# A change to a kernel

A Trainium2 kernel in Tile for eight cores. Each change is traced through the code before it is run; then its result is given, and at the end why.

## The inputs

From the reference program:

~~~python
D_MODEL = 1024
BATCH = 1
SEQ = 1024
DEPTH = 1
DA_HEADS = 4
DA_QK_DIM = 64
DA_V_DIM = 2 * DA_QK_DIM
DA_QK_WIDTH = DA_HEADS * 2 * DA_QK_DIM
DA_WIDTH = DA_HEADS * DA_V_DIM
DN_HEADS = 4
DN_K_DIM = 128
DN_V_DIM = 128
DN_WIDTH = DN_HEADS * DN_V_DIM
DN_QKV_WIDTH = DN_HEADS * (2 * DN_K_DIM + DN_V_DIM)
CONV_WIDTH = 4
CHUNK = 64
MIX_WIDTH = DA_WIDTH + DN_WIDTH
D_FF = 4 * D_MODEL
Q_BLOCK = 128
EPS = 1e-6
IN_WIDTH = 2 * DA_QK_WIDTH + DA_WIDTH + DN_QKV_WIDTH + DN_WIDTH + 2 * DN_HEADS
SPLIT_1 = DA_QK_WIDTH
SPLIT_2 = SPLIT_1 + DA_QK_WIDTH
SPLIT_3 = SPLIT_2 + DA_WIDTH
SPLIT_4 = SPLIT_3 + DN_QKV_WIDTH
SPLIT_5 = SPLIT_4 + DN_WIDTH
SPLIT_6 = SPLIT_5 + DN_HEADS
kernel_name = "hymba_diffattn_gdn_sqrelu"
_drawn_inputs = setup_float32
def setup_float32(seed: int = 0) -> dict:
    key = jax.random.key(0)
    ks = jax.random.split(key, 20)
    f32 = jnp.float32
    nrm = lambda k, shape, s: jax.random.normal(k, shape, f32) * s
    dt = jnp.exp(jax.random.uniform(ks[12], (DEPTH, DN_HEADS), f32, math.log(1e-3), math.log(1e-1)))
    return {
        "x": jax.random.normal(ks[0], (BATCH, SEQ, D_MODEL), f32),
        "norm1_w": 1.0 + nrm(ks[1], (DEPTH, D_MODEL), 0.02),
        "w_in": nrm(ks[2], (DEPTH, D_MODEL, IN_WIDTH), D_MODEL ** -0.5),
        "lambda_q1": nrm(ks[3], (DEPTH, DA_QK_DIM), 0.1),
        "lambda_k1": nrm(ks[4], (DEPTH, DA_QK_DIM), 0.1),
        "lambda_q2": nrm(ks[5], (DEPTH, DA_QK_DIM), 0.1),
        "lambda_k2": nrm(ks[6], (DEPTH, DA_QK_DIM), 0.1),
        "q_norm_w": 1.0 + nrm(ks[7], (DEPTH, DA_QK_DIM), 0.02),
        "k_norm_w": 1.0 + nrm(ks[8], (DEPTH, DA_QK_DIM), 0.02),
        "da_out_norm_w": 1.0 + nrm(ks[9], (DEPTH, DA_V_DIM), 0.02),
        "conv_w": nrm(ks[10], (DEPTH, CONV_WIDTH, DN_QKV_WIDTH), CONV_WIDTH ** -0.5),
        "A_log": jnp.log(jax.random.uniform(ks[11], (DEPTH, DN_HEADS), f32, 1.0, 16.0)),
        "dt_bias": dt + jnp.log(-jnp.expm1(-dt)),
        "dn_out_norm_w": 1.0 + nrm(ks[13], (DEPTH, DN_V_DIM), 0.02),
        "w_out": nrm(ks[14], (DEPTH, MIX_WIDTH, D_MODEL), MIX_WIDTH ** -0.5),
        "norm2_w": 1.0 + nrm(ks[15], (DEPTH, D_MODEL), 0.02),
        "w_up": nrm(ks[16], (DEPTH, D_MODEL, D_FF), D_MODEL ** -0.5),
        "w_down": nrm(ks[17], (DEPTH, D_FF, D_MODEL), D_FF ** -0.5),
    }
def setup_float32(seed=0):
    import zlib
    import numpy as np
    out = dict(_drawn_inputs(seed))
    spreads = {}
    factors = {'lambda_q1': 4.156,
     'lambda_k1': 3.019,
     'lambda_q2': 8.0,
     'q_norm_w': 5.334,
     'k_norm_w': 5.876,
     'da_out_norm_w': 5.063,
     'dn_out_norm_w': 7.342,
     'norm2_w': 3.504}
    for name, (base, spread) in spreads.items():
        noise = np.random.default_rng([zlib.crc32(name.encode()), seed]).standard_normal(out[name].shape)
        drawn = base * np.exp(spread * noise) if base else spread * noise
        out[name] = __import__('jax').numpy.asarray(drawn.astype(out[name].dtype))
    for name, factor in factors.items():
        out[name] = (out[name] * factor).astype(out[name].dtype)
    return out
def setup_inputs():
    return {k: jnp.asarray(v).astype(jnp.bfloat16) for k, v in setup_float32(0).items()}
~~~

## The kernel

This version passes the check below. Parts that the changes do not touch are left out, as marked.

~~~python
import numpy as np
import ml_dtypes
from concourse import mybir
import concourse.bass as bass
BF = mybir.dt.bfloat16
F32 = mybir.dt.float32
F16 = mybir.dt.float16
A = mybir.AluOpType
AF = mybir.ActivationFunctionType
X = mybir.AxisListType.X
EPS = 1e-6
NEG = -1e30
NWU = 6
def input_shard_spec():
    return {}
def _consts():
    p = np.arange(128)[:, None]
    f = np.arange(128)[None, :]
    h = {"ident": (p == f)}
    h["m1"] = -((f == p + 1) & (p % 2 == 0)).astype(np.float32)
    for s in (2, 4, 8, 16, 32, 64):
        m = (p // (2 * s) == f // (2 * s)) & (p % (2 * s) < s) & (f % (2 * s) >= s)
# ... lines 23 to 31 left out
def kernel(tc, ins, outs):
    nc = tc.nc
    V, S, G, T = nc.vector, nc.scalar, nc.gpsimd, nc.tensor
    pid = nc.partition_id()
    off = pid * 128 + (pid // 4) * 1024
    hd = pid % 4
    x = ins["x"][0]
    win = ins["w_in"][0]
# ... lines 40 to 42 left out
    with tc.sbuf_pool(name="main", bufs=1) as sb:
# ... lines 44 to 48 left out
        pre = pre_cm.__enter__()
        xo = mid.tile([128, 1024], BF, name="xo")
        nc.sync.dma_start(out=xo[:], in_=x[bass.ds(pid * 128, 128), :])
        chh = mid.tile([128, ch_np.shape[1]], F16, name="chh")
        cht = nc.inline_tensor(ch_np, name="cht")
        cb = mid.tile([128, cb_np.shape[1]], BF, name="cb")
        cbt = nc.inline_tensor(cb_np, name="cbt")
        pa = sb.tile([20, 128], BF, name="pa")
        pb = sb.tile([12, 128], BF, name="pb")
        wab = sb.tile([128, 8, 8], BF, name="wab")
        adt = sb.tile([128, 2, 4], BF, name="adt")
        lamv = pre.tile([128, 4, 64], BF, name="lamv")
        w = pre.tile([128, 8, 3, 128], BF, name="w")
        S.dma_start(out=pa[0:8, :], in_=ins["norm1_w"][0].rearrange("(k p) -> k p", p=128))
        S.dma_start(out=wab[:], in_=win[:, 3584:3592].rearrange("(k p) c -> p k c", p=128))
        S.dma_start(out=adt[:, 0, :], in_=ins["A_log"][0:1, :].to_broadcast([128, 4]))
        S.dma_start(out=adt[:, 1, :], in_=ins["dt_bias"][0:1, :].to_broadcast([128, 4]))
# ... lines 66 to 79 left out
        H = {n: chh[:, i * 128:(i + 1) * 128] for i, n in enumerate(hn)}
        C = {n: cb[:, i * 128:(i + 1) * 128] for i, n in enumerate(bn)}
        ident, identB = H["ident"], C["ident"]
        levels = (2, 4, 8, 16, 32, 64)
        D2 = pre.tile([128, 1024], F16, name="D2")
        E2 = pre.tile([128, 1024], F16, name="E2")
        br = pre.tile([128, 1024], F16, name="br")
        sca = pre.tile([128, 4, 8], F32, name="sca")
        gp = pre.tile([128, 2, 8], BF, name="gp")
        ng = pre.tile([128, 3, 8], F32, name="ng")
        b16 = pre.tile([128, 8], F16, name="b16")
        cwd = pre.tile([128, 12, 128], F16, name="cwd")
        Xf = {s: pre.tile([128, 2, 512], F16, name="Xf%d" % s) for s in levels}
        Ls_ = {s: pre.tile([128, 2, 512], F16, name="Ls%d" % s) for s in levels}
        xob = mid.tile([128, 8, 128], BF, name="xob")
        mine = mid.tile([128, 8, 128], F16, name="mine")
        xq = [pre.tile([128, 8, 2, 128], F16, name="xq%d" % q) for q in range(4)]
        w16 = pre.tile([128, 8, 256], F16, name="w16")
        w16v = pre.tile([128, 8, 128], F16, name="w16v")
        g = pre.tile([128, 8], F32, name="g")
        sp1 = pre.tile([128, 8], F32, name="sp1")
        gc = pre.tile([128, 2, 8], F32, name="gc")
        gown = sb.tile([128, 8], F32, name="gown")
        gall = pre.tile([128, 8, 8], F32, name="gall")
        snd = sb.tile([128, 8, 128], BF, name="snd")
        rcv = sb.tile([128, 8, 128], BF, name="rcv")
        par = sb.tile([128, 20], F32, name="par")
        prb = sb.tile([128, 12], F32, name="prb")
        n1, n2, onw, qkw = par[:, 0:8], prb[:, 0:8], prb[:, 8:10], prb[:, 10:12]
        epsc = sb.tile([128, 2], F32, name="epsc")
        V.memset(epsc[:, 0:1], EPS)
        V.memset(epsc[:, 1:2], 1.0)
        P = pre.tile([128, 3, 1027], F16, name="P")
        V.memset(P[:, :, 0:3], 0.0)
        wz = mid.tile([128, 8, 512], BF, name="wz")
        wo = mid.tile([128, 8, 1024], BF, name="wo")
        wu = mid.tile([128, 8, NWU * 512], BF, name="wu")
        zs = sb.tile([128, 512], F32, name="zs")
        S.preload_act_table_set("natural_log_exp_and_others")
        with tc.sbuf_pool(name="fr", bufs=1) as wk, tc.psum_pool(name="frp", bufs=1) as ps:
            wrm = wk.tile([128, 512], BF, name="wrm")
            V.memset(wrm[:], 0.0)
            wps = ps.tile([128, 512], F32, name="wps", tag="pp", bufs=5)
            def warm(n):
                for _ in range(n):
                    T.matmul(wps[:], wrm[:, 0:128], wrm[:], start=True, stop=True)
# ... lines 126 to 128 left out
            jk = wk.tile([128, 1024], BF, name="jk")
            ss = wk.tile([128, 1], F32, name="ss")
# ... lines 131 to 133 left out
            xs_ = wk.tile([128, 1024], F16, name="xs_")
            V.tensor_scalar(xs_[:], xo[:], ss[:], None, A.mult)
            tp = ps.tile([128, 8, 128], F16, name="tp", tag="xtp", bufs=1)
# ... lines 137 to 143 left out
            pap = ps.tile([128, 20], F32, name="pap", tag="tiny", bufs=1)
            T.matmul(pap[:], pa[:], identB[0:20, 0:20], start=True, stop=True)
            V.tensor_copy(par[:], pap[:])
            wab2 = wk.tile([128, 8, 8], F16, name="wab2")
            V.tensor_tensor(wab2[:], wab[:], n1.unsqueeze(2).to_broadcast([128, 8, 8]), A.mult)
            ab = ps.tile([128, 8], F32, name="ab", tag="tiny", bufs=1)
# ... lines 150 to 153 left out
            def fold(k, c0, c1):
                V.tensor_scalar(w16[:, k, c0:c1], wf[:, k, c0:c1], n1[:, k:k + 1], None, A.mult)
            xs = wk.tile([128, 8], F32, name="xs")
            V.tensor_tensor(xs[:, 0:4], ab[:, 0:4], adt[:, 1, :], A.add)
            V.tensor_scalar(xs[:, 4:8], ab[:, 4:8], -1.0, None, A.mult)
            sp = wk.tile([128, 8], F32, name="sp")
# ... lines 160 to 162 left out
            eA = wk.tile([128, 4], F32, name="eA")
            S.activation(eA[:], adt[:, 0, :], AF.Exp)
            S.preload_act_table_set("exp_and_others")
            V.scalar_tensor_tensor(gown[:], xs[:], 0.0, sp[:], A.max, A.add)
# ... lines 167 to 169 left out
            with tc.collective(replica_groups=groups, shared_outs=[t[:] for t in xq] + [gall[:]], sems=5) as cc:
# ... lines 171 to 177 left out
                G.dma_start(out=cb[:, 128:], in_=cbt[:, 128:])
                G.dma_start(out=w[:, :, 2, :], in_=win[:, bass.ds(off + 1024, 128)].rearrange("(k p) c -> p k c", p=128))
# ... lines 180 to 185 left out
            for t in (4, 5, 6, 7, 0, 1, 2, 3, 8, 9, 10, 11):
                V.tensor_scalar(cwd[:, t, :], ident, par[:, 8 + t:9 + t], 0.5, A.mult, A.mult)
            def xfi(*lv):
                for s in lv:
                    V.tensor_copy(Xf[s][:].rearrange("p b (i f) -> p (b i) f", f=128), ident.unsqueeze(1).to_broadcast([128, 8, 128]))
            xfi(2, 4)
            G.tensor_copy(wz[0:1, 0, 0:2], xq[3][0:1, 0, 0, 0:2])
            nc.sync.dma_start(out=wz[:], in_=win[:, 3072:3584].rearrange("(k p) c -> p k c", p=128))
            for e in range(2):
                nc.sync.dma_start(out=wo[:, 4 * e:4 * e + 4, :], in_=ins["w_out"][0][512 * e:512 * e + 512, :].rearrange("(k p) c -> p k c", p=128))
# ... lines 196 to 200 left out
            for c in jh[1:]:
                pp[c] = ps.tile([128, 512], F32, name="pp", tag="pp", bufs=5)
            def pmm(q, js):
                for (j, hf) in js:
                    for k in range(2):
                        T.matmul(pp[j, hf][:], w16[:, 2 * q + k, j * 128:(j + 1) * 128], xq[q][:, 4 * hf:4 * hf + 4, k, :],
                                 start=(q == 0 and k == 0), stop=(q == 3 and k == 1))
            pmm(0, jh)
            pmm(1, jh)
            V.tensor_copy(g[:], gall[:, :, bass.ds(hd, 1)])
            V.tensor_copy(sp1[:], gall[:, :, bass.ds(hd + 4, 1)])
            V.tensor_copy(gp[:, 0, :], g[:])
            V.tensor_tensor(gp[:, 1, :], g[:], gp[:, 0, :], A.subtract)
            S.activation(sca[:, 0, :], sp1[:], AF.Exp, scale=-1.0)
            V.tensor_copy(b16[:], sca[:, 0, :])
            xfi(8)
            pbp = ps.tile([128, 12], F32, name="pbp", tag="tiny", bufs=1)
# ... lines 218 to 221 left out
            for n, c in enumerate(jh):
# ... lines 223 to 229 left out
        ms_cm.__exit__(None, None, None)
        ms_cm = tc.manual_schedule(engines={mybir.EngineType.Activation, mybir.EngineType.PE, mybir.EngineType.DVE, mybir.EngineType.Pool})
        ms_cm.__enter__()
        def foldv():
            for k in range(8):
                G.tensor_scalar(w16v[:, k, :], w[:, k, 2, :], n1[:, k:k + 1], None, A.mult)
        with tc.If(pid < 4) as cond:
            with tc.sbuf_pool(name="at", bufs=1) as wk, tc.psum_pool(name="atp", bufs=1) as ps:
                def bank(name, dt=F32, w_=512):
                    return ps.tile([128, w_], dt, name=name, tag="bk", bufs=6)
                lt = wk.tile([128, 2, 64], F32, name="lt")
                ls = wk.tile([128, 2], F32, name="ls")
                sgn = wk.tile([128, 2], F32, name="sgn")
                qkf = wk.tile([128, 2], F32, name="qkf")
                qT = wk.tile([128, 1024], F16, name="qT")
                kT = wk.tile([128, 1024], F16, name="kT")
                vt = wk.tile([128, 8, 130], F16, name="vt")
                onz = wk.tile([128, 128], F16, name="onz")
                osq = wk.tile([128, 8], F32, name="osq")
                S.preload_act_table_set("natural_log_exp_and_others")
                G.memset(onz[:], 1.0)
                G.memset(vt[:, :, 128:129], 1.0)
                V.tensor_scalar(qkf[:, 0:1], qkw[:, 0:1], 0.125, None, A.mult)
                V.tensor_copy(qkf[:, 1:2], qkw[:, 1:2])
                pvs = [None, None]
                def vproj(hf, i0, i1):
                    if i0 == 0:
                        pvs[hf] = ps.tile([128, 4, 128], F32, name="pv", tag="o", bufs=2)
                    pv = pvs[hf]
                    for i in range(i0, i1):
                        for k in range(8):
                            T.matmul(pv[:, i, :], xq[k // 2][:, 4 * hf + i, k % 2, :], w16v[:, k, :], start=(k == 0), stop=(k == 7))
                    if i1 == 4:
                        S.copy(vt[:, 4 * hf:4 * hf + 4, 0:128], pv[:])
                nq = {}
                def nsq(j, hf):
                    Pj = P[:, j, 3 + hf * 512:515 + hf * 512]
                    sq = wk.tile([128, 512], BF, name="sq", tag="sq", bufs=4)
                    V.tensor_tensor(sq[:], Pj, Pj, A.mult)
                    nq[j, hf] = sq
                def nss(j):
                    sm = bank("sm")
                    for i in range(8):
                        T.matmul(sm[:, 2 * i:2 * i + 2], nq[j, i // 4][:, (i % 4) * 128:(i % 4 + 1) * 128], C["bones"].rearrange("p (c f) -> p c f", c=2)[:, :, 0], start=True, stop=True)
                    rf = wk.tile([128, 8, 2], F32, name="rf", tag="rf", bufs=2)
                    rr = wk.tile([128, 8, 2], F16, name="rr", tag="rr", bufs=2)
                    S.activation(rf[:].rearrange("p a b -> p (a b)"), sm[:, 0:16], AF.Ln, bias=epsc[:, 0:1], scale=1.0 / 64)
                    S.activation(rr[:].rearrange("p a b -> p (a b)"), rf[:].rearrange("p a b -> p (a b)"), AF.Exp, scale=-0.5)
                    nq[j] = rr
                def nbc(j, hf):
                    nb = bank("nb")
                    for i in range(4):
                        for c in range(2):
                            T.matmul(nb[c * 64:(c + 1) * 64, i * 128:(i + 1) * 128], nq[j][:, 4 * hf + i, c:c + 1].to_broadcast([128, 64]), ident, start=True, stop=True)
                    nq[j, hf, 0] = nb
                def nfin(j, hf, dst):
                    Pj = P[:, j, 3 + hf * 512:515 + hf * 512]
                    V.scalar_tensor_tensor(dst[:, hf * 512:(hf + 1) * 512], Pj, qkf[:, j:j + 1], nq[j, hf, 0][:], A.mult, A.mult)
                cs_ = [slice(0, 64), slice(64, 128)]
                nms, dgs, pts, oss, ocs = {}, {}, {}, {}, {}
                def halves(i):
                    n = (i + 1) * 128
                    return [(b, min(n, b + 512)) for b in range(0, n, 512)]
                def a_half(i, h):
                    b, e = halves(i)[h]
                    n = (i + 1) * 128
                    if h == 0:
                        nms[i] = wk.tile([128, 2, 2], F32, name="nm", tag="nm", bufs=3)
                    sc = [bank("sc") for c in range(2)]
                    for c in range(2):
                        T.matmul(sc[c][:, 0:e - b], qT[cs_[c], i * 128:n], kT[cs_[c], b:e], start=True, stop=e < n)
                    if e == n:
                        for c in range(2):
                            T.matmul(sc[c][:, e - b - 128:e - b], C["ident"], C["causal"], start=False, stop=True)
                    for c in range(2):
                        V.tensor_reduce(nms[i][:, h, c:c + 1], sc[c][:, 0:e - b], X, A.max, negate=True)
                def a_fin(i):
                    nm = nms[i]
                    if len(halves(i)) == 2:
                        V.tensor_tensor(nm[:, 0, :], nm[:, 0, :], nm[:, 1, :], A.min)
                    dg = wk.tile([128, 2, 128], F16, name="dg", tag="dg", bufs=3)
                    for c in range(2):
                        V.tensor_scalar(dg[:, c, :], ident, nm[:, 0, c:c + 1], None, A.mult)
                    dgs[i] = dg
                def b_half(i, h):
                    b, e = halves(i)[h]
                    n = (i + 1) * 128
                    if h == 0:
                        pts[i] = wk.tile([128, 2, 1024], F16, name="pT", tag="pT", bufs=3)
                    st = [bank("st") for c in range(2)]
                    for j in range(b, e, 128):
                        for c in range(2):
                            T.matmul(st[c][:, j - b:j - b + 128], kT[cs_[c], j:j + 128], qT[cs_[c], i * 128:n], start=(j == b), stop=True, skip_group_check=True)
                    if e == n:
                        for c in range(2):
                            T.matmul(st[c][:, i * 128 - b:i * 128 - b + 128], C["ident"], C["mnq"], start=False, stop=True, skip_group_check=True)
                    for c in range(2):
                        T.matmul(st[c][:, 0:e - b].rearrange("p (a f) -> p a f", f=128), onz[:], dgs[i][:, c, :].unsqueeze(1).to_broadcast([128, (e - b) // 128, 128]),
                                 start=False, stop=True, skip_group_check=True)
                    for c in range(2):
                        S.activation(pts[i][:, c, b:e], st[c][:, 0:e - b], AF.Exp)
                def c_p(i):
                    o = ps.tile([128, 2, 256], F32, name="o", tag="o", bufs=2)
                    for c in range(2):
                        for j in range(i + 1):
                            T.matmul(o[:, c, 0:129], pts[i][:, c, j * 128:(j + 1) * 128], vt[:, j, 0:129], start=(j == 0), stop=(j == i))
                    ocs[i] = (o, wk.tile([128, 2], F32, name="li", tag="li", bufs=2))
                def c_l(i):
                    o, li = ocs[i]
                    V.reciprocal(li[:], o[:, :, 128])
                    V.tensor_tensor(li[:], li[:], sgn[:], A.mult)
                def c_t(i):
                    o, li = ocs[i]
                    t1 = wk.tile([128, 128], F32, name="t1", tag="t1", bufs=2)
                    S.activation(t1[:], o[:, 1, 0:128], AF.Copy, scale=li[:, 1:2])
                    ocs[i] = (o, li, t1)
                def c_o(i):
                    o, li, t1 = ocs[i]
                    os_ = wk.tile([128, 128], F32, name="os_", tag="os", bufs=4)
                    V.scalar_tensor_tensor(os_[:], o[:, 0, 0:128], li[:, 0:1], t1[:], A.mult, A.add)
                    oss[i] = os_
                def c_q(i):
                    jk2 = wk.tile([128, 128], F32, name="jk2", tag="jk2", bufs=2)
                    S.activation(jk2[:], oss[i][:], AF.Square, accum_out=osq[:, i:i + 1])
                def c_n(a, b):
                    S.activation(osq[:, a:b + 1], osq[:, a:b + 1], AF.Ln, bias=epsc[:, 0:1], scale=1.0 / 128)
                    S.activation(osq[:, a:b + 1], osq[:, a:b + 1], AF.Exp, scale=-0.5)
                def c_s(a, b):
                    for i in (a, b):
                        V.tensor_scalar(snd[:, i, :], oss[i][:], osq[:, i:i + 1], None, A.mult)
                zb = []
                def z_p(k0, k1):
                    if k0 == 0:
                        zb.append(bank("z"))
                    for k in range(k0, k1):
                        T.matmul(zb[0][:], xob[:, k, :], wz[:, k, :], start=(k == 0), stop=(k == 7))
                foldv()
                nsq(1, 0)
                nsq(1, 1)
                nss(1)
                nsq(0, 0)
                nsq(0, 1)
                nss(0)
                nbc(1, 0)
                nfin(1, 0, kT)
                vproj(0, 0, 2)
                nbc(0, 0)
                nfin(0, 0, qT)
                nbc(1, 1)
                nfin(1, 1, kT)
                nbc(0, 1)
                nfin(0, 1, qT)
                for i in range(2):
                    V.tensor_tensor(lt[:, i, :], lamv[:, 2 * i, :], lamv[:, 2 * i + 1, :], A.mult)
                V.tensor_reduce(ls[:], lt[:], X, A.add)
                S.activation(ls[:], ls[:], AF.Exp)
                a_half(3, 0)
                vproj(0, 2, 4)
                a_fin(3)
# ... lines 389 to 394 left out
                for t in range(1, 10):
                    a = order[t] if t < 8 else None
                    b = order[t - 1] if t < 9 else None
                    c = order[t - 2] if t >= 2 else None
                    if a is not None:
                        a_half(a, 0)
                    if t == 1:
                        vproj(1, 0, 2)
                    if c is not None:
                        c_p(c)
                        c_l(c)
                    if b is not None:
                        b_half(b, 0)
                    if c is not None:
                        c_t(c)
                    if a is not None and len(halves(a)) == 2:
                        a_half(a, 1)
                    if a is not None:
                        a_fin(a)
                    if t == 1:
                        vproj(1, 2, 4)
                    if t in (6, 7, 8):
                        z_p(3 * (t - 6), min(8, 3 * (t - 6) + 3))
                    if b is not None and len(halves(b)) == 2:
                        b_half(b, 1)
                    if t == 8:
                        S.copy(zs[:], zb[0][:])
                    if c is not None:
                        c_o(c)
                        c_q(c)
# ... lines 425 to 434 left out
        with cond.Else():
            with tc.sbuf_pool(name="dn", bufs=1) as wk, tc.psum_pool(name="dnp", bufs=1) as ps:
                def bank(name, dt=F32, w_=512):
                    return ps.tile([128, w_], dt, name=name, tag="bk", bufs=7)
                def bc4(ap):
                    return ap.unsqueeze(1).to_broadcast([128, 4, 128])
                def v4(ap):
                    return ap.rearrange("p (a b) -> p a b", a=4)
                def pick(ap, s, hi):
                    return ap.rearrange("p (a t s) -> p a t s", t=2, s=s)[:, :, hi, :]
                mhalf = wk.tile([128, 1], F32, name="mhalf")
                V.memset(mhalf[:], -0.5)
                hat = wk.tile([128, 3, 1024], F16, name="hat")
                qh, kh, vh = hat[:, 0, :], hat[:, 1, :], hat[:, 2, :]
                qn = wk.tile([128, 1024], F16, name="qn")
                kn = wk.tile([128, 1024], F16, name="kn")
                uw = wk.tile([128, 8, 256], F16, name="uw")
                QKT = wk.tile([128, 8, 128], F16, name="QKT")
                AT = wk.tile([128, 8, 128], F16, name="AT")
                Qe = wk.tile([128, 8, 128], F16, name="Qe")
                kdec = wk.tile([128, 8, 128], F16, name="kdec")
                cum = ps.tile([128, 2, 8], F32, name="cum", tag="tiny", bufs=1)
                def gate_p():
                    for r, cn in enumerate(("tri", "ones")):
                        for q in range(2):
                            T.matmul(cum[:, r, :], C[cn], gp[:, q, :], start=(q == 0), stop=(q == 1))
                def gate_v():
                    V.tensor_copy(gc[:], cum[:])
                    V.tensor_scalar(ng[:, 0, :], gc[:, 0, :], -1.0, None, A.mult)
                    V.tensor_tensor(ng[:, 1, :], gc[:, 0, :], sp1[:], A.subtract)
                    V.tensor_tensor(ng[:, 2, :], gc[:, 1, :], gc[:, 0, :], A.subtract)
                def gate_s():
                    S.activation(sca[:, 1:3, :], ng[:, 1:3, :], AF.Exp)
                    S.activation(sca[:, 3, :], gc[:, 1, :], AF.Exp)
                    V.tensor_scalar(sca[:, 1, :], sca[:, 1, :], -1.0, None, A.mult)
                ths = {}
                def conv_p(hf, j):
                    cp = bank("cp")
                    for t in range(4):
                        T.matmul(cp[:], cwd[:, 4 * j + t, :], P[:, j, hf * 512 + t:hf * 512 + t + 512], start=(t == 0), stop=(t == 3))
                    ths[hf, j] = cp
                def conv_t(hf, j):
                    th = wk.tile([128, 512], F32, name="th", tag="th", bufs=2)
                    S.activation(th[:], ths[hf, j][:], AF.Tanh)
                    ths[hf, j] = (th, ths[hf, j])
                def conv_h(hf, j):
                    th, cp = ths[hf, j]
                    V.scalar_tensor_tensor(hat[:, j, hf * 512:(hf + 1) * 512], th[:], 1.0, cp[:], A.add, A.mult)
                def rows(b):
                    R2 = bank("R2")
                    for i in range(4):
                        for q in range(2):
                            T.matmul(R2[:, i * 128:(i + 1) * 128], gp[:, q, 4 * b + i:4 * b + i + 1].to_broadcast([128, 128]), C["tri"],
                                     start=(i == 0 and q == 0), stop=True, skip_group_check=True)
                    return R2
                def decay_p(b):
                    R2 = rows(b)
                    for i in range(4):
                        T.matmul(R2[:, i * 128:(i + 1) * 128], C["ident"], C["mnq"], start=False, stop=True, skip_group_check=True)
                    return R2
                def decay_s(b, R2):
                    for i in range(4):
                        n = 4 * b + i
                        S.activation(D2[:, n * 128:(n + 1) * 128], R2[:, i * 128:(i + 1) * 128], AF.Exp, bias=ng[:, 0, n:n + 1])
                def erow_s(b, R2):
                    S.activation(E2[:, b * 512:(b + 1) * 512], R2[:], AF.Exp)
                def betas_p(b):
                    B = bank("B")
                    for i in range(4):
                        T.matmul(B[:, i * 128:(i + 1) * 128], b16[:, 4 * b + i:4 * b + i + 1].to_broadcast([128, 128]), ident, start=True, stop=True)
                    return B
                def betas_s(b, B):
                    S.copy(br[:, b * 512:(b + 1) * 512], B[:])
                def betas_g(b):
                    bs = slice(b * 512, (b + 1) * 512)
                    V.tensor_tensor(br[:, bs], br[:, bs], D2[:, bs], A.mult)
                sqs, rrs = {}, {}
                def nrm_q(b, j):
                    bs = slice(b * 512, (b + 1) * 512)
                    sq = wk.tile([128, 512], BF, name="sq", tag="sq", bufs=2)
                    V.tensor_tensor(sq[:], hat[:, j, bs], hat[:, j, bs], A.mult)
                    sqs[b, j] = sq
                def nrm_s(b, j):
                    sq = sqs[b, j]
                    s2 = ps.tile([128, 4], F32, name="s2", tag="tiny", bufs=1)
                    for i in range(4):
                        T.matmul(s2[:, i:i + 1], sq[:, i * 128:(i + 1) * 128], C["ones"][:, 0:1], start=True, stop=True)
                    rs = wk.tile([128, 4], F32, name="rs", tag="rs", bufs=2)
                    V.tensor_scalar(rs[:], s2[:], EPS, 1.0 if j == 1 else 128.0, A.add, A.mult)
                    rr = wk.tile([128, 4], F16, name="rr", tag="rr", bufs=4)
                    G.tensor_tensor(rr[:], rs[:], mhalf[:].to_broadcast([128, 4]), A.pow)
                    rrs[b, j] = rr
                def nrm_b(b, j):
                    rr = rrs[b, j]
                    nb = bank("nb")
                    for i in range(4):
                        T.matmul(nb[:, i * 128:(i + 1) * 128], rr[:, i:i + 1].to_broadcast([128, 128]), ident, start=True, stop=True)
                    rrs[b, j] = nb
                def nrm_n(b, j):
                    bs = slice(b * 512, (b + 1) * 512)
                    V.tensor_tensor((kn if j == 1 else qn)[:, bs], hat[:, j, bs], rrs[b, j][:], A.mult)
# ... lines 536 to 539 left out
                def kk_p(b):
                    KK = bank("KK")
                    for i in range(4):
                        T.matmul(KK[:, ls_[i]], kn[:, css[b][i]], kn[:, css[b][i]], start=True, stop=True)
                    kks[b] = KK
                def msk(b, s):
                    LT = st_[b][5]
                    hv = lambda ap: ap.rearrange("p (a u t s) -> p a u t s", a=4, t=2, s=s)[:, :, :, 1, :]
                    mv = pick(H["m%d" % s], s, 1).unsqueeze(1).to_broadcast([128, 4, 64 // s, s])
                    (V if s <= 4 else G).tensor_tensor(hv(st_[b][0][s]), hv(LT[:]), mv, A.mult)
                def build_l(b):
                    bs = slice(b * 512, (b + 1) * 512)
                    LT = wk.tile([128, 512], F16, name="LT", tag="LT", bufs=2)
                    V.tensor_tensor(LT[:], kks[b][:], br[:, bs], A.mult)
                    L1 = wk.tile([128, 512], F16, name="L1", tag="L1", bufs=2)
                    V.tensor_tensor(v4(L1[:]), v4(LT[:]), bc4(H["m1"]), A.mult)
                    tt = wk.tile([128, 512], F16, name="tt", tag="tt", bufs=2)
                    tm = wk.tile([128, 512], F16, name="tm", tag="tm", bufs=2)
                    rhs = wk.tile([128, 4, 256], F16, name="rhs", tag="rhs", bufs=2)
                    qg = wk.tile([128, 512], F16, name="qg", tag="qg", bufs=2)
                    st_[b] = ({s: Ls_[s][:, b, :] for s in levels}, tt, tm, rhs, qg, LT, L1)
                def build_tt(b):
                    V.tensor_tensor(v4(st_[b][1][:]), v4(st_[b][6][:]), bc4(ident), A.add)
                def build_t(b):
                    L1, tm = st_[b][6], st_[b][2]
                    t0 = bank("t0")
                    T.matmul(v4(t0[:]), ident, bc4(ident), start=True, stop=True, skip_group_check=True)
                    for i in range(4):
                        T.matmul(t0[:, ls_[i]], L1[:, ls_[i]], ident, start=False, stop=True, skip_group_check=True)
                    S.copy(tm[:], t0[:])
                qks = {}
                def q_p(b):
                    QK = bank("QK")
                    for i in range(4):
                        T.matmul(QK[:, ls_[i]], kn[:, css[b][i]], qn[:, css[b][i]], start=True, stop=True)
                    qks[b] = QK
                def q_v(b):
                    bs = slice(b * 512, (b + 1) * 512)
                    V.tensor_tensor(QKT[:, 4 * b:4 * b + 4, :].rearrange("p a b -> p (a b)"), qks[b][:], D2[:, bs], A.mult)
                    G.tensor_tensor(st_[b][4][:], qn[:, bs], E2[:, bs], A.mult)
                def sc4(q, b):
                    return sca[:, q, 4 * b:4 * b + 4].unsqueeze(2).to_broadcast([128, 4, 128])
                tps = {}
                def tk_p(b):
                    tk = ps.tile([128, 4, 128], F16, name="tk", tag="bk", bufs=7)
                    for i in range(4):
                        T.transpose(tk[:, i, :], kn[:, css[b][i]], ident)
                    tps["k", b] = tk
                def tk_s(b):
                    rhs = st_[b][3]
                    tks = wk.tile([128, 4, 128], F16, name="tks", tag="tks", bufs=2)
                    S.copy(tks[:], tps["k", b][:])
                    G.tensor_tensor(rhs[:, :, 128:256], tks[:], sc4(1, b), A.mult)
                    G.tensor_tensor(kdec[:, 4 * b:4 * b + 4, :], tks[:], sc4(2, b), A.mult)
                def tv_p(b):
                    tv = ps.tile([128, 4, 128], F16, name="tv", tag="bk", bufs=7)
                    for i in range(4):
                        T.transpose(tv[:, i, :], vh[:, css[b][i]], ident)
                    tps["v", b] = tv
                def tv_s(b):
                    rhs = st_[b][3]
                    tvs = wk.tile([128, 4, 128], F16, name="tvs", tag="tks", bufs=2)
                    S.copy(tvs[:], tps["v", b][:])
                    G.tensor_tensor(rhs[:, :, 0:128], tvs[:], sc4(0, b), A.mult)
                def lev_x(b, s):
                    Ls, tm = st_[b][0], st_[b][2]
                    xf = Xf[s][:, b, :]
                    Xp = bank("Xp", w_=256)
                    for i in range(4):
                        T.matmul(Xp[:, i * 64:(i + 1) * 64], Ls[s][:, ls_[i]], pick(tm[:, ls_[i]], s, 0), start=True, stop=True)
                    S.copy(pick(xf, s, 0), Xp[:].rearrange("p (a s) -> p a s", s=s))
# ... lines 611 to 624 left out
                def solve_u(b):
                    tt, rhs = st_[b][1], st_[b][3]
                    for hp in range(2):
                        up = bank("up")
                        for q in range(2):
                            i = 2 * hp + q
                            T.matmul(up[:, q * 256:(q + 1) * 256], tt[:, ls_[i]], rhs[:, i, :], start=True, stop=True)
                        dst = uw[:, 4 * b + 2 * hp:4 * b + 2 * hp + 2, :].rearrange("p a b -> p (a b)")
                        if hp == 0:
                            S.copy(dst, up[:])
                        else:
                            V.tensor_copy(dst, up[:])
                def solve_a(b):
                    qg = st_[b][4]
                    ch = [4 * b + i for i in range(4)]
                    Ap = bank("Ap")
                    for i, n in enumerate(ch):
                        T.matmul(Ap[:, ls_[i]], uw[:, n, 128:256], kdec[:, n, :], start=True, stop=True)
                    S.copy(AT[:, 4 * b:4 * b + 4, :].rearrange("p a b -> p (a b)"), Ap[:])
                def solve_q(b):
                    qg = st_[b][4]
                    ch = [4 * b + i for i in range(4)]
                    Qp = bank("Qp")
                    for i, n in enumerate(ch):
                        T.matmul(Qp[:, ls_[i]], uw[:, n, 128:256], QKT[:, n, :], start=True, stop=False)
                        T.matmul(Qp[:, ls_[i]], ident, qg[:, ls_[i]], start=False, stop=True)
                    S.copy(Qe[:, 4 * b:4 * b + 4, :].rearrange("p a b -> p (a b)"), Qp[:])
                state = [None]
                sp_ = {}
                def scan_u(n):
                    sp_[n] = bank("sp_", w_=128)
                    T.matmul(sp_[n][:], kdec[:, n, :], uw[:, n, 0:128], start=True, stop=(n == 0), skip_group_check=True)
                omq = wk.tile([128, 8], F32, name="omq")
                ops = {}
                def scan_s(n):
                    st = state[0]
                    if n > 0:
                        T.matmul(sp_[n][:], AT[:, n, :], st[:], start=False, stop=True, skip_group_check=True)
                    new = wk.tile([128, 128], F16, name="st", tag="st", bufs=9)
                    if n == 0:
                        V.tensor_copy(new[:], sp_[n][:])
                    else:
                        V.scalar_tensor_tensor(new[:], st[:], sca[:, 3, n:n + 1], sp_[n][:], A.mult, A.add)
                    state[0] = new
                    return new
                def outp(n, st):
                    op = bank("op", w_=128)
                    T.matmul(op[:], QKT[:, n, :], uw[:, n, 0:128], start=True, stop=(n == 0))
                    if n > 0:
                        T.matmul(op[:], Qe[:, n, :], st[:], start=False, stop=True)
                    os_ = wk.tile([128, 128], F32, name="os_", tag="os", bufs=2)
                    S.activation(os_[:], op[:], AF.Square, accum_out=omq[:, n:n + 1])
                    ops[n] = op
                def fin(ns):
                    gs = slice(ns[0], ns[-1] + 1)
                    S.activation(omq[:, gs], omq[:, gs], AF.Ln, bias=epsc[:, 0:1], scale=1.0 / 128)
                    S.activation(omq[:, gs], omq[:, gs], AF.Exp, scale=-0.5)
                def fin2(ns):
                    for n in ns:
                        V.tensor_scalar(snd[:, n, :], ops[n][:], omq[:, n:n + 1], None, A.mult)
                vps = {}
                def vproj(hf, q):
                    if q == 0:
                        vps[hf] = bank("vps")
                    for k in range(2):
                        T.matmul(vps[hf][:], w16v[:, 2 * q + k, :], xq[q][:, 4 * hf:4 * hf + 4, k, :],
                                 start=(q == 0 and k == 0), stop=(q == 3 and k == 1))
                def vevac(hf):
                    S.copy(P[:, 2, 3 + hf * 512:3 + (hf + 1) * 512], vps[hf][:])
                zb = []
                def z_p(k0, k1):
                    if k0 == 0:
                        zb.append(bank("z"))
                    for k in range(k0, k1):
                        T.matmul(zb[0][:], xob[:, k, :], wz[:, k, :], start=(k == 0), stop=(k == 7))
                foldv()
# ... lines 701 to 856 left out
        with tc.collective(replica_groups=groups, shared_outs=[rcv[:]], sems=1) as cc:
            (rs,) = cc.sems
            inc = cc.remote_dma_broadcast_einops(rcv[:], snd[:], remote_sem=rs, rearrange="R p S f -> S p R f")
            wd = wdp.tile([128, 32, 1024], BF, name="wd")
            cc.wait_inc(rs, inc, acquire=[rcv[:]])
        wu2 = wdp.tile([128, 8, (8 - NWU) * 512], BF, name="wu2")
# ... lines 863 to 869 left out
        with tc.sbuf_pool(name="tl", bufs=1) as wk, tc.psum_pool(name="tlp", bufs=1) as ps:
            sz = wk.tile([128, 4, 128], BF, name="sz")
            S.activation(sz[:].rearrange("p a b -> p (a b)"), zs[:], AF.Silu)
            wp = ps.tile([128, 512], F32, name="wp", tag="bk", bufs=4)
            for k in range(2):
                T.matmul(wp[:], xob[:, k, :], wz[:, k, :], start=True, stop=True)
            onf = wk.tile([128, 2], F32, name="onf")
# ... lines 877 to 880 left out
            mT = wk.tile([128, 8, 128], BF, name="mT")
            for hf in range(2):
                mp = ps.tile([128, 4, 128], BF, name="mp", tag="tp", bufs=2)
# ... lines 884 to 889 left out
            x1 = wk.tile([128, 1024], F32, name="x1")
            x1b = wk.tile([128, 1024], BF, name="x1b")
            ssx = wk.tile([128, 4], F32, name="ssx")
            fin = wk.tile([128, 4, 256], BF, name="fin")
            u = wk.tile([128, 32, 128], BF, name="u")
            h2 = wk.tile([128, 8, 128], BF, name="h2")
            yps, hps, ups = {}, {}, {}
            def yq(q):
                hs = slice(q * 256, (q + 1) * 256)
                yp = ps.tile([128, 512], F32, name="yp", tag="bk", bufs=4)
                for k in range(8):
                    T.matmul(yp[:, 0:256], mT[:, k, :], wo[:, k, hs], start=(k == 0), stop=(k == 7))
                V.tensor_tensor(x1b[:, hs], yp[:, 0:256], xo[:, hs], A.add)
                yps[q] = yp
            def hq(q):
                hs = slice(q * 256, (q + 1) * 256)
                hp = ps.tile([128, 2, 128], BF, name="hp", tag="tp", bufs=2)
                for i in range(2):
                    T.transpose(hp[:, i, :], x1b[:, q * 256 + i * 128:q * 256 + (i + 1) * 128], C["ident"])
                V.tensor_tensor(h2[:, 2 * q:2 * q + 2, :], hp[:], n2[:, 2 * q:2 * q + 2].unsqueeze(2).to_broadcast([128, 2, 128]), A.mult)
            def xq1(q):
                hs = slice(q * 256, (q + 1) * 256)
                V.tensor_tensor(x1[:, hs], yps[q][:, 0:256], xo[:, hs], A.add)
                S.activation(fin[:, q, :], x1[:, hs], AF.Square, accum_out=ssx[:, q:q + 1])
            def upm(m, k0, k1):
                if k0 == 0:
                    ups[m] = ps.tile([128, 4, 128], F32, name="upp", tag="bk", bufs=4)
                for i in range(4):
                    fb = (4 * m + i) * 128
                    for k in range(k0, k1):
                        T.matmul(ups[m][:, i, :], (wu[:, k, fb:fb + 128] if m < NWU else wu2[:, k, fb - NWU * 512:fb - NWU * 512 + 128]), h2[:, k, :],
                                 start=(i == 0 and k == 0), stop=True, skip_group_check=True)
                if k1 == 8:
                    rl = wk.tile([128, 4, 128], BF, name="rl", tag="rl", bufs=2)
                    S.activation(rl[:], ups[m][:], AF.Relu)
                    V.tensor_tensor(u[:, 4 * m:4 * m + 4, :], rl[:], rl[:], A.mult)
# ... lines 926 to 943 left out
            r2s = wk.tile([128, 1], F32, name="r2s")
# ... lines 945 to 947 left out
            allo = wk.tile([128, 4, 8, 256], BF, name="allo")
            for c in range(4):
                dp = ps.tile([128, 256], F32, name="dp", tag="dp", bufs=2)
# ... lines 951 to 962 left out
~~~

## The check

Each version is built for the chip and then run in the instruction-level simulator with its race detector on. The run must end, and the outputs must be finite and agree with the reference within bounds. A version can fail by a data race, a semaphore race, a deadlock, NaN or inf, wrong values, a read of memory that it has not written, or a refusal by the build. The simulator fills memory that was never written with NaN and refuses most reads of bytes that still belong to an earlier tile. Tile gives a tile its slot at its first write; tiles of one tag take their slots in the order in which the code first writes them, while other ready work may be reordered; a deadlock over slots is found when the kernel is built.

## Change 1, to the kernel above

~~~diff
--- before.py
+++ after.py
@@ -95,6 +95,7 @@
         mine = mid.tile([128, 8, 128], F16, name="mine")
         xq = [pre.tile([128, 8, 2, 128], F16, name="xq%d" % q) for q in range(4)]
         w16 = pre.tile([128, 8, 256], F16, name="w16")
+        sqk = pre.tile([128, 512], BF, name="sqk")
         w16v = pre.tile([128, 8, 128], F16, name="w16v")
         g = pre.tile([128, 8], F32, name="g")
         sp1 = pre.tile([128, 8], F32, name="sp1")
@@ -175,8 +176,8 @@
                         remote_sem=cc.sems[q], repeat="R p f -> S p R f"))
                     if q == 1:
                         incg = cc.remote_dma_broadcast_einops(gall[:], gown[:], remote_sem=cc.sems[4], repeat="R p f -> S p R f")
+                G.dma_start(out=w[:, :, 2, :], in_=win[:, bass.ds(off + 1024, 128)].rearrange("(k p) c -> p k c", p=128))
                 G.dma_start(out=cb[:, 128:], in_=cbt[:, 128:])
-                G.dma_start(out=w[:, :, 2, :], in_=win[:, bass.ds(off + 1024, 128)].rearrange("(k p) c -> p k c", p=128))
                 G.dma_start(out=chh[:, 128:], in_=cht[:, 128:])
                 cc.wait_inc(cc.sems[0], incs[0], acquire=[xq[0][:]])
                 cc.wait_inc(cc.sems[1], incs[1], acquire=[xq[1][:]])
@@ -219,6 +220,10 @@
             V.tensor_copy(prb[:], pbp[:])
             pmm(2, jh)
             xfi(16, 32, 64)
+            for k in range(4):
+                V.tensor_scalar(w16v[:, k, :], w[:, k, 2, :], n1[:, k:k + 1], None, A.mult)
+            for k in range(4, 8):
+                G.tensor_scalar(w16v[:, k, :], w[:, k, 2, :], n1[:, k:k + 1], None, A.mult)
             for n, c in enumerate(jh):
                 pmm(3, [c])
                 j, hf = c
@@ -227,12 +232,11 @@
                     S.copy(dst, pp[c][:])
                 else:
                     V.tensor_copy(dst, pp[c][:])
+                if n == 1:
+                    V.tensor_tensor(sqk[:], P[:, 1, 3:515], P[:, 1, 3:515], A.mult)
         ms_cm.__exit__(None, None, None)
         ms_cm = tc.manual_schedule(engines={mybir.EngineType.Activation, mybir.EngineType.PE, mybir.EngineType.DVE, mybir.EngineType.Pool})
         ms_cm.__enter__()
-        def foldv():
-            for k in range(8):
-                G.tensor_scalar(w16v[:, k, :], w[:, k, 2, :], n1[:, k:k + 1], None, A.mult)
         with tc.If(pid < 4) as cond:
             with tc.sbuf_pool(name="at", bufs=1) as wk, tc.psum_pool(name="atp", bufs=1) as ps:
                 def bank(name, dt=F32, w_=512):
@@ -267,20 +271,21 @@
                     sq = wk.tile([128, 512], BF, name="sq", tag="sq", bufs=4)
                     V.tensor_tensor(sq[:], Pj, Pj, A.mult)
                     nq[j, hf] = sq
-                def nss(j):
+                def nss(hf):
                     sm = bank("sm")
-                    for i in range(8):
-                        T.matmul(sm[:, 2 * i:2 * i + 2], nq[j, i // 4][:, (i % 4) * 128:(i % 4 + 1) * 128], C["bones"].rearrange("p (c f) -> p c f", c=2)[:, :, 0], start=True, stop=True)
-                    rf = wk.tile([128, 8, 2], F32, name="rf", tag="rf", bufs=2)
-                    rr = wk.tile([128, 8, 2], F16, name="rr", tag="rr", bufs=2)
-                    S.activation(rf[:].rearrange("p a b -> p (a b)"), sm[:, 0:16], AF.Ln, bias=epsc[:, 0:1], scale=1.0 / 64)
-                    S.activation(rr[:].rearrange("p a b -> p (a b)"), rf[:].rearrange("p a b -> p (a b)"), AF.Exp, scale=-0.5)
-                    nq[j] = rr
+                    for j in (1, 0):
+                        for i in range(4):
+                            T.matmul(sm[:, 8 * j + 2 * i:8 * j + 2 * i + 2], nq[j, hf][:, i * 128:(i + 1) * 128], C["bones"].rearrange("p (c f) -> p c f", c=2)[:, :, 0], start=True, stop=True)
+                    rf = wk.tile([128, 16], F32, name="rf", tag="rf", bufs=2)
+                    rr = wk.tile([128, 2, 4, 2], F16, name="rr", tag="rr", bufs=2)
+                    S.activation(rf[:], sm[:, 0:16], AF.Ln, bias=epsc[:, 0:1], scale=1.0 / 64)
+                    S.activation(rr[:].rearrange("p j a b -> p (j a b)"), rf[:], AF.Exp, scale=-0.5)
+                    nq[hf] = rr
                 def nbc(j, hf):
                     nb = bank("nb")
                     for i in range(4):
                         for c in range(2):
-                            T.matmul(nb[c * 64:(c + 1) * 64, i * 128:(i + 1) * 128], nq[j][:, 4 * hf + i, c:c + 1].to_broadcast([128, 64]), ident, start=True, stop=True)
+                            T.matmul(nb[c * 64:(c + 1) * 64, i * 128:(i + 1) * 128], nq[hf][:, j, i, c:c + 1].to_broadcast([128, 64]), ident, start=True, stop=True)
                     nq[j, hf, 0] = nb
                 def nfin(j, hf, dst):
                     Pj = P[:, j, 3 + hf * 512:515 + hf * 512]
@@ -297,10 +302,13 @@
                         nms[i] = wk.tile([128, 2, 2], F32, name="nm", tag="nm", bufs=3)
                     sc = [bank("sc") for c in range(2)]
                     for c in range(2):
-                        T.matmul(sc[c][:, 0:e - b], qT[cs_[c], i * 128:n], kT[cs_[c], b:e], start=True, stop=e < n)
+                        T.matmul(sc[c][:, 0:e - b], qT[cs_[c], i * 128:n], kT[cs_[c], b:e], start=True, stop=True, skip_group_check=True)
                     if e == n:
-                        for c in range(2):
-                            T.matmul(sc[c][:, e - b - 128:e - b], C["ident"], C["causal"], start=False, stop=True)
+                        for hh in range(2):
+                            for c in range(2):
+                                r = (hh + c) % 2
+                                f0 = e - b - 128 + 64 * r
+                                T.matmul(sc[c][:, f0:e - b], C["ident"][cs_[r], :], C["causal"][cs_[r], 64 * r:128], start=False, stop=True, skip_group_check=True)
                     for c in range(2):
                         V.tensor_reduce(nms[i][:, h, c:c + 1], sc[c][:, 0:e - b], X, A.max, negate=True)
                 def a_fin(i):
@@ -308,8 +316,8 @@
                     if len(halves(i)) == 2:
                         V.tensor_tensor(nm[:, 0, :], nm[:, 0, :], nm[:, 1, :], A.min)
                     dg = wk.tile([128, 2, 128], F16, name="dg", tag="dg", bufs=3)
-                    for c in range(2):
-                        V.tensor_scalar(dg[:, c, :], ident, nm[:, 0, c:c + 1], None, A.mult)
+                    V.tensor_scalar(dg[:, 0, :], ident, nm[:, 0, 0:1], None, A.mult)
+                    G.tensor_scalar(dg[:, 1, :], ident, nm[:, 0, 1:2], None, A.mult)
                     dgs[i] = dg
                 def b_half(i, h):
                     b, e = halves(i)[h]
@@ -321,11 +329,17 @@
                         for c in range(2):
                             T.matmul(st[c][:, j - b:j - b + 128], kT[cs_[c], j:j + 128], qT[cs_[c], i * 128:n], start=(j == b), stop=True, skip_group_check=True)
                     if e == n:
+                        for hh in range(2):
+                            for c in range(2):
+                                r = (hh + c) % 2
+                                f0 = i * 128 - b
+                                T.matmul(st[c][:, f0:f0 + 64 + 64 * r], C["ident"][cs_[r], :], C["mnq"][cs_[r], 0:64 + 64 * r], start=False, stop=True, skip_group_check=True)
+                    na = (e - b) // 128
+                    for hh in range(2):
                         for c in range(2):
-                            T.matmul(st[c][:, i * 128 - b:i * 128 - b + 128], C["ident"], C["mnq"], start=False, stop=True, skip_group_check=True)
-                    for c in range(2):
-                        T.matmul(st[c][:, 0:e - b].rearrange("p (a f) -> p a f", f=128), onz[:], dgs[i][:, c, :].unsqueeze(1).to_broadcast([128, (e - b) // 128, 128]),
-                                 start=False, stop=True, skip_group_check=True)
+                            r = (hh + c) % 2
+                            T.matmul(st[c][:, 0:e - b].rearrange("p (a f) -> p a f", f=128)[:, :, cs_[r]], onz[cs_[r], :],
+                                     dgs[i][cs_[r], c, cs_[r]].unsqueeze(1).to_broadcast([64, na, 64]), start=False, stop=True, skip_group_check=True)
                     for c in range(2):
                         S.activation(pts[i][:, c, b:e], st[c][:, 0:e - b], AF.Exp)
                 def c_p(i):
@@ -356,25 +370,26 @@
                     S.activation(osq[:, a:b + 1], osq[:, a:b + 1], AF.Exp, scale=-0.5)
                 def c_s(a, b):
                     for i in (a, b):
-                        V.tensor_scalar(snd[:, i, :], oss[i][:], osq[:, i:i + 1], None, A.mult)
+                        G.tensor_scalar(snd[:, i, :], oss[i][:], osq[:, i:i + 1], None, A.mult)
                 zb = []
                 def z_p(k0, k1):
                     if k0 == 0:
                         zb.append(bank("z"))
                     for k in range(k0, k1):
                         T.matmul(zb[0][:], xob[:, k, :], wz[:, k, :], start=(k == 0), stop=(k == 7))
-                foldv()
-                nsq(1, 0)
+                nq[1, 0] = sqk
+                nsq(0, 0)
                 nsq(1, 1)
+                nsq(0, 1)
+                vproj(0, 0, 2)
+                nss(0)
+                vproj(0, 2, 3)
                 nss(1)
-                nsq(0, 0)
-                nsq(0, 1)
-                nss(0)
                 nbc(1, 0)
                 nfin(1, 0, kT)
-                vproj(0, 0, 2)
                 nbc(0, 0)
                 nfin(0, 0, qT)
+                vproj(0, 3, 4)
                 nbc(1, 1)
                 nfin(1, 1, kT)
                 nbc(0, 1)
@@ -384,7 +399,7 @@
                 V.tensor_reduce(ls[:], lt[:], X, A.add)
                 S.activation(ls[:], ls[:], AF.Exp)
                 a_half(3, 0)
-                vproj(0, 2, 4)
+                vproj(1, 0, 2)
                 a_fin(3)
                 V.memset(sgn[:, 0:1], 1.0)
                 V.tensor_tensor(sgn[:, 1:2], ls[:, 1:2], ls[:, 0:1], A.subtract)
@@ -398,21 +413,19 @@
                     c = order[t - 2] if t >= 2 else None
                     if a is not None:
                         a_half(a, 0)
+                    if b is not None:
+                        b_half(b, 0)
+                    if a is not None and len(halves(a)) == 2:
+                        a_half(a, 1)
                     if t == 1:
-                        vproj(1, 0, 2)
+                        vproj(1, 2, 4)
                     if c is not None:
                         c_p(c)
-                        c_l(c)
-                    if b is not None:
-                        b_half(b, 0)
-                    if c is not None:
-                        c_t(c)
-                    if a is not None and len(halves(a)) == 2:
-                        a_half(a, 1)
                     if a is not None:
                         a_fin(a)
-                    if t == 1:
-                        vproj(1, 2, 4)
+                    if c is not None:
+                        c_l(c)
+                        c_t(c)
                     if t in (6, 7, 8):
                         z_p(3 * (t - 6), min(8, 3 * (t - 6) + 3))
                     if b is not None and len(halves(b)) == 2:
@@ -697,7 +710,6 @@
                         zb.append(bank("z"))
                     for k in range(k0, k1):
                         T.matmul(zb[0][:], xob[:, k, :], wz[:, k, :], start=(k == 0), stop=(k == 7))
-                foldv()
                 conv_p(0, 1)
                 conv_t(0, 1)
                 gate_p()
~~~

### Trace

1. The diff, hunk by hunk.
 - `sqk`, [128, 512] BF in `pre`: 1024 B per partition.
 - Two `G.dma_start` lines swap places (`w[:, :, 2, :]` and `cb[:, 128:]`).
 - The fold into `w16v` leaves `foldv` and comes before the branch: k 0..3 on V, k 4..7 on G.
 - At `n == 1`, V squares `P[:, 1, 3:515]` into `sqk`. `foldv` is removed, and with it both of its calls.
 - `nss` goes by `hf`; `rf` and `rr` are reshaped; `nbc` re-indexes.
 - `a_half`: the causal mask becomes four K=64 matmuls into `sc[c]`, tag "bk".
 - `a_fin`: `dg[:, 1, :]` moves to G.
 - `b_half`: the `mnq` and `onz` matmuls are split into K=64 halves.
 - `c_s` moves to G. The setup and loop orders change (tags "bk" and "o").

2. Space, with `pre`, `mid`, `sb` and `dn` open together.
 - `pre`: 512 + 6144 + 6144 + 288 (`sca`, `gp`, `ng`, `b16`) + 3072 + 12288 + 12288 + 16384 + 4096 + 2048 + 64 + 64 + 256 + 6176 = 69824.
 - `mid`, taking 8 matrices in `chh` and 6 in `cb`: 2048 + 2048 + 1536 + 2048 + 2048 + 8192 + 16384 + 49152 = 83456.
 - `sb` is about 6976.
 - `dn`, as printed, is about 48640 (`hat` 6144, `uw` 4096, four [8, 128] tiles 8192, `rhs` 4096, `st` 2304 and the rest).
 - The sum is 208896, and 209920 with `sqk`. The Trainium skill's SBUF page gives about 208 KiB usable, 212992. About 3 KiB remains, less whatever the left-out lines allocate (lev_t is left out). The printed lines show no overflow.

3. DMA swap and fold. The DMA of `w[:, :, 2, :]` is still issued before the first new `V.tensor_scalar(w16v[:, k, :], w[:, k, 2, :], n1[...])`, and Tile puts a wait on it. `n1` is `par[:, 0:8]`, written by `V.tensor_copy(par[:], pap[:])` long before. All operands are in SBUF, so G is legal. Both branches read all eight k, and 4 + 4 writes cover them. `cb[:, 128:]` is only delayed, and its readers wait on it.

4. Is `P[:, 1, 3:515]` written when `sqk` reads it? The evacuation at trip n writes the chunk of `jh[n]`; the definition of `jh` is left out. At n == 1, chunks `jh[0]` and `jh[1]` are evacuated, so the read is good if (1, 0) is one of them. No printed line contradicts that. On the delta cores the square is unused.

5. `nss`. For hf 0 it reads `nq[1, 0] = sqk` and `nq[0, 0]`, set by `nsq(0, 0)`; for hf 1, `nsq(1, 1)` and `nsq(0, 1)`. Columns 8j + 2i + c fill 0..15, and `rr` viewed [2, 4, 2] puts (j, i, c) at 8j + 2i + c. `nbc` reads `nq[hf][:, j, i, c:c + 1]`. The integer keys 0 and 1 do not clash with the tuple keys. "rr" has two slots and two tiles; "sq" has four slots and three tiles. The indices agree.

6. Mask values in `a_half`, at i = 3: b = 0, e = n = 512. For r = 0, f0 = 384, rows 0..63 and 128 columns; for r = 1, f0 = 448, rows 64..127 and columns 64..127. A causal mask is nonzero only at key > query, so rows 64..127 have nothing in columns 0..63. The shapes match: lhsT [64, 128], rhs [64, 128 − 64r]. In `b_half`, `mnq` is nonzero at query < key: rows 0..63 need columns 0..63, rows 64..127 need all 128. That matches `0:64 + 64 * r`. The constants themselves are partly left out (_consts).

7. `onz` halves: `dgs[i][cs_[r], c, cs_[r]]` is the diagonal block and the off-diagonal blocks are zero, so the sum equals the earlier K=128 product. The rhs is [64, na, 64] and the output [128, na, 64]. `start=False` follows a bank whose scores already set the bits. The values are right.

8. Slots and deadlock. "bk" order per trip: sc pair, st pair, sc pair, (z), st pair, the same sequence of first writes as before. The reduces and exps that free them come earlier on V and S. "o": pv(0) ends at `vproj(0, 3, 4)`, pv(1) at `vproj(1, 2, 4)` in t = 1, and the first `c_p` is at t = 2 with both copies issued. At t, `c_o` reads o before t + 2 needs its slot. `dg` and `nm` have three slots. G's `dg[:, 1]` is issued before the `b_half` of the next trip, and every wait points to an earlier line. No cycle appears.

9. Engine moves. `c_s` on G reads `oss`, `osq` and writes `snd`, all SBUF. Each Q7 core handles its own 16 partitions, and `osq` comes from S through Tile's semaphores. This closes.

10. Which row tiles write which bank? The old code sent `qT[cs_[c]]` to `sc[c]` only, so row tile c kept to bank c, and the mask used K=128 across the whole array. The new mask loop issues (c0, r0), (c1, r1), (c0, r1), (c1, r0). Bank `sc[0]` thus takes a matmul from rows 0..63 and then one from rows 64..127. Does anything separate them? Both are on T, with no cross-engine wait between them.

11. The Trainium skill's PSUM page says different row tiles may not access one bank at the same time, that software has to keep them apart, and that doing so raises the collision error. Its TensorE page says matmuls start and end in program order, yet those in different row groups run concurrently. Queue order is therefore not separation. By Tile's own rule, queue order between two TensorE instructions is not enough across row tiles.

12. By hand, at i = 3: (c0, r0) streams 128 columns on rows 0..63 into `sc[0]`. (c1, r1) streams 64 columns on rows 64..127 into `sc[1]` beside it and ends about halfway. (c0, r1) needs only rows 64..127, so it can start into `sc[0]` while (c0, r0) still writes its last 64 columns. They also add to the same columns 448..511.

13. `b_half`: the `mnq` (c0, r1) streams 128 columns on rows 64..127 into `st[0]`, while (c1, r0) takes 64 on rows 0..63. The `onz` (c0, r0) then follows on rows 0..63 into `st[0]`, again possibly beside (c0, r1). Alternating c spaces the pairs, but unequal widths defeat that. The pattern recurs in every diagonal block.

14. Weighing. Values, shapes, slots and legality close on the printed lines, with `jh` and the remaining space unseen. The open fault is two row tiles writing one PSUM bank with nothing ordering them, first met in `a_half(3, 0)`. Whether the detector tracks overlap within TensorE is the uncertainty. The forecast is a PSUM bank conflict, with a pass not far behind.

Verdict before the run: it fails with a data race (chance of passing: 46 in 100).

### Result

The version failed with a data race.

~~~text
concourse.bass_interp.WorkerRaceCondition: Worker process crashed during simulation: 1 (exit code 1), 2 (exit code 1), 3 (exit code 1), 4 (exit code 1)
Worker 1 raised bass_rust.PsumBankConflict: PSUM bank conflict (core 0): PE WRITE(sc_522) and the earlier PE WRITE(sc_522) both use PSUM bank 2, partitions 0-31, and nothing orders them: the earlier instruction is PE instruction #310 and engine PE is only synchronized with PE instructions through #256. PSUM collision: two Tensor Engine matmuls from different row tiles (stationary operands at SBUF partitions 0 and 64, tiling mode 64x128) write the same PSUM bank quadrant (partitions 0-127 and 0-127) without ordering. The PE array runs different row tiles of one tiling mode concurrently; on trn2 [cut]
Prior Instruction I-526 :  PE Matmult out=[dt.float32@sc_522_set+384:[[512, 128], [1, 128]]] in=[dt.bfloat16@cb_115_set+256:[[768, 64], [1, 128]], dt.bfloat16@cb_115_set:[[768, 64], [1, 128]]] start_tensor_calc=False stop_tensor_calc=True tile_size=(64, 128) tile_position=(0, 0) ldweights=False  layer=timed_kernel
Current Instruction I-528 :  PE Matmult out=[dt.float32@sc_522_set+448:[[512, 128], [1, 64]]] in=[dt.bfloat16@cb_115_set+49472:[[768, 64], [1, 64]], dt.bfloat16@cb_115_set+49152:[[768, 64], [1, 128]]] start_tensor_calc=False stop_tensor_calc=True tile_size=(64, 128) tile_position=(64, 0) ldweights=False  update:S[PE_88]+=5 layer=timed_kernel
Prior Instruction Traceback:
File "kernel.py", line 401, in kernel
a_half(3, 0)
File "kernel.py", line 311, in a_half
T.matmul(sc[c][:, f0:e - b], C["ident"][cs_[r], :], C["causal"][cs_[r], 64 * r:128], start=False, stop=True, skip_group_check=True)
~~~

## Trying a fix

Steps 10 to 12 found it: I-526 is (c0, r0) and I-528 is (c0, r1) in `a_half(3, 0)`, both writing bank 2 of `sc_522` from partitions 0 and 64. Step 13's `mnq` and `onz` halves repeat it. One K=128 matmul per bank removes both.

~~~diff
--- before.py
+++ after.py
@@ -305,9 +305,6 @@
                         T.matmul(sc[c][:, 0:e - b], qT[cs_[c], i * 128:n], kT[cs_[c], b:e], start=True, stop=True, skip_group_check=True)
                     if e == n:
-                        for hh in range(2):
-                            for c in range(2):
-                                r = (hh + c) % 2
-                                f0 = e - b - 128 + 64 * r
-                                T.matmul(sc[c][:, f0:e - b], C["ident"][cs_[r], :], C["causal"][cs_[r], 64 * r:128], start=False, stop=True, skip_group_check=True)
+                        for c in range(2):
+                            T.matmul(sc[c][:, e - b - 128:e - b], C["ident"], C["causal"], start=False, stop=True, skip_group_check=True)
                     for c in range(2):
                         V.tensor_reduce(nms[i][:, h, c:c + 1], sc[c][:, 0:e - b], X, A.max, negate=True)
@@ -330,15 +327,10 @@
                             T.matmul(st[c][:, j - b:j - b + 128], kT[cs_[c], j:j + 128], qT[cs_[c], i * 128:n], start=(j == b), stop=True, skip_group_check=True)
                     if e == n:
-                        for hh in range(2):
-                            for c in range(2):
-                                r = (hh + c) % 2
-                                f0 = i * 128 - b
-                                T.matmul(st[c][:, f0:f0 + 64 + 64 * r], C["ident"][cs_[r], :], C["mnq"][cs_[r], 0:64 + 64 * r], start=False, stop=True, skip_group_check=True)
+                        for c in range(2):
+                            T.matmul(st[c][:, i * 128 - b:i * 128 - b + 128], C["ident"], C["mnq"], start=False, stop=True, skip_group_check=True)
                     na = (e - b) // 128
-                    for hh in range(2):
-                        for c in range(2):
-                            r = (hh + c) % 2
-                            T.matmul(st[c][:, 0:e - b].rearrange("p (a f) -> p a f", f=128)[:, :, cs_[r]], onz[cs_[r], :],
-                                     dgs[i][cs_[r], c, cs_[r]].unsqueeze(1).to_broadcast([64, na, 64]), start=False, stop=True, skip_group_check=True)
+                    for c in range(2):
+                        T.matmul(st[c][:, 0:e - b].rearrange("p (a f) -> p a f", f=128), onz[:],
+                                 dgs[i][:, c, :].unsqueeze(1).to_broadcast([128, na, 128]), start=False, stop=True, skip_group_check=True)
                     for c in range(2):
                         S.activation(pts[i][:, c, b:e], st[c][:, 0:e - b], AF.Exp)
~~~

Each score bank again takes K=64 matmuls from row tile c only, and the mask and `onz` matmuls that follow use K=128, which is the pattern that passed before the change. The `sc` and `st` tile count, their order and the SBUF total stay the same. The early fold, `sqk`, the regrouped `nss`, the moves to G and the new trip order remain. What the first stop may have hidden is a later fault in the loop or in the left-out `c_s` calls, but those traced clean, so a pass is likely. Chance of passing: 86 in 100.

The patched version passed the check.

The run confirms that one K=128 matmul per bank for `causal`, `mnq` and `onz` clears the check; it was not run on a chip. The patch cures the fault and gives up the three row-half splits. No run tested the `b_half` hunks alone. "bank 2 of `sc_522`" should read PSUM bank 2, which holds `sc_522`. "those traced clean" goes too far for the left-out `c_s` calls: step 9 traced only the body.

## Why change 1 failed

The rule comes from the message and from the Trainium skill's PSUM page: different row tiles of one tiling mode may run concurrently and must not write one PSUM bank quadrant unordered. Before the change `sc[c]` and `st[c]` took K=64 matmuls from row tile c only, and the mask and `onz` matmuls used the full array.

A chip may be harmed too, though this pair was not run on one: that page records measured collisions, error 1004 at four or more columns per matmul. These writes are 128 and 64 columns wide.

The trace in hindsight. The forecast was right, and steps 10 to 12 decided it. One detail of step 12 does not hold: by the rule that step 11 quotes, matmuls end in program order, so (c1, r1), issued after (c0, r0), does not end halfway through it. Step 13's remark on unequal widths leans on the same timing. The verdict does not need it, because for writes from different row tiles of one tiling mode to one bank quadrant the detector asks only whether something orders them.

The result settles the doubt of step 14, whether the detector follows overlap within TensorE: it does. Step 13's `b_half` sites are the same fault by the code, but no run reported them; the patched version has none of the three splits.

Steps 2, 4 and 6 rested on left-out lines (the full pools, `jh`, `_consts`). The patched version keeps the fold, `sqk` and the Pool moves and passes, so the doubts of steps 2 and 4 close in the check. Step 6's doubt stays open, because the patched version no longer has the mask halves.

To carry over. When a full-array matmul is split by rows, as into K=64 halves here, list the row tile of every matmul that writes each PSUM bank. Two different row tiles of one tiling mode that write one bank quadrant need an ordering beyond TensorE queue order, and alternating banks between them does not supply it.
